# A change to a kernel

A Trainium2 kernel in Tile. Each change is traced through the code before it is run; then its result is given, and at the end why.

## The inputs

From the reference program:

~~~python
D_MODEL = 1024
BATCH = 1
SEQ = 512
DEPTH = 2
CHUNK = 64
HEAD_DIM = 64
SWA_HEADS = 8
SWA_KV_HEADS = 2
SWA_GROUP = SWA_HEADS // SWA_KV_HEADS
SWA_WINDOW = 128
SWA_WIN_CHUNKS = (SWA_WINDOW + CHUNK - 1) // CHUNK
RWKV_HEADS = 4
RWKV_W_RANK = 64
RWKV_A_RANK = 64
RWKV_G_RANK = 128
RWKV_GN_EPS = 64e-5
FOX_HEADS = 4
FOX_BLOCK = 128
DSA_HEADS = 4
IDX_HEADS = 4
IDX_DIM = 64
DSA_TOPK_MAX = 256
DSA_BLOCK = 128
D_FF = 2816
N_EXPERTS = 8
TOP_K = 2
D_FF_EXPERT = 1408
N_DENSE = (DEPTH + 1) // 2
N_MOE = DEPTH // 2
N_BRANCHES = 4
DN_ALPHA = (2 * DEPTH) ** 0.25
DN_BETA = (8 * DEPTH) ** -0.25
LN_EPS = 1e-5
ATTN_SCALE = HEAD_DIM ** -0.5
IDX_SCALE = IDX_DIM ** -0.5
IDX_W_SCALE = IDX_HEADS ** -0.5
SWA_Q = SWA_HEADS * HEAD_DIM
SWA_KV = SWA_KV_HEADS * HEAD_DIM
RWKV_W = RWKV_HEADS * HEAD_DIM
FOX_W = FOX_HEADS * HEAD_DIM
DSA_W = DSA_HEADS * HEAD_DIM
MIX_WIDTHS = (SWA_Q, RWKV_W, FOX_W, DSA_W)
MIX_WIDTH = SWA_Q + RWKV_W + FOX_W + DSA_W
D_IN = sum(IN_GROUPS)
~~~

The reference program's inputs, by name, type and shape:

~~~text
x: float32 [1, 512, 1024]
w_in: float32 [2, 1024, 7368]
swa_sinks: float32 [2, 8]
rwkv_mu: float32 [2, 1024]
rwkv_w0: float32 [2, 256]
rwkv_w_up: float32 [2, 64, 256]
rwkv_a0: float32 [2, 256]
rwkv_a_up: float32 [2, 64, 256]
rwkv_g_up: float32 [2, 128, 256]
rwkv_k_k: float32 [2, 256]
rwkv_k_a: float32 [2, 256]
rwkv_r_k: float32 [2, 4, 64]
rwkv_gn_g: float32 [2, 256]
rwkv_gn_b: float32 [2, 256]
fox_f_bias: float32 [2, 4]
gate_bias: float32 [2, 4, 1024]
w_branch: float32 [2, 1280, 1024]
w_out: float32 [2, 1024, 1024]
ln_g: float32 [2, 2, 1024]
ln_b: float32 [2, 2, 1024]
ffn_w1: float32 [1, 1024, 2816]
ffn_w3: float32 [1, 1024, 2816]
ffn_w2: float32 [1, 2816, 1024]
router_w: float32 [1, 1024, 8]
router_b: float32 [1, 8]
exp_w1: float32 [1, 8, 1024, 1408]
exp_w3: float32 [1, 8, 1024, 1408]
exp_w2: float32 [1, 8, 1408, 1024]
~~~

## The kernel

This version passes the check below. Parts that the changes do not touch are left out, as marked.

~~~python
import math
from contextlib import ExitStack
import numpy as np
import concourse.bass as bass
import concourse.tile as tile
from concourse import mybir
F32 = mybir.dt.float32
F32R = mybir.dt.float32r
BF16 = mybir.dt.bfloat16
I32 = mybir.dt.int32
AF = mybir.ActivationFunctionType
OP = mybir.AluOpType
AX = mybir.AxisListType
PSUM = bass.MemoryType.PSUM
P = 128
T = 512
D = 1024
KB = D // P
TB = T // P
FF = 2816
FB = FF // P
NE = 8
FE = 1408
EB = FE // P
C = 64
NCH = T // C
ALPHA = math.sqrt(2.0)
NEG = -1.0e30
REPL = -3.4e38
INADM = -3.0e38
SWA0, RWKV0, FOX0, DSA0, GATE0 = 0, 768, 1792, 2564, 3272
TAGS = dict(rw=26, qk=10, o=12, pt=7, v=4, x=8, lc=4)
WBUFS = (2, 3)
# ... lines 34 to 39 stand in the diff
NVC = 456
# ... lines 41 to 47 stand in the diff
        self.pp = ctx.enter_context(tc.tile_pool(name="pp", bufs=2, space=PSUM))
        with tc.tile_pool(name="tmpc", bufs=1) as tp:
            self.consts(tp)
        self.scope = ctx.enter_context(ExitStack())
        self.vec = self.scope.enter_context(tc.tile_pool(name="vec", bufs=1))
        self.sp = self.scope.enter_context(tc.tile_pool(name="sp", bufs=2))
        self.rf = self.scope.enter_context(tc.tile_pool(name="rf", bufs=1))
    def tap(self, name, ap):
        if name in self.taps:
            self.nc.sync.dma_start(self.taps[name], ap)
    def ps(self, tag):
        return self.pp.tile([P, 512], F32, name="ps_" + tag, tag=tag, bufs=PTAGS[tag])
    def bt(self, tag, dt=F32):
        return self.rf.tile([P, T], dt, name="bt_" + tag, tag=tag, bufs=TAGS[tag])
    def raw(self):
        return self.wp.tile([P, 1024], F32, name="wraw", tag="wraw", bufs=WBUFS[0])
    def split(self, src, n, tag="w"):
        nc = self.nc
        hi = self.wp.tile([P, 1024], F32R, name="whi", tag="whi", bufs=WBUFS[1])
        lo = self.wp.tile([P, 1024], F32R, name="wlo", tag="wlo", bufs=WBUFS[1])
        shp = src.shape
        h, l = hi[:, :n], lo[:, :n]
# ... lines 70 to 72 left out
        with self.tc.high_priority():
            nc.scalar.copy(h, src)
            nc.vector.tensor_sub(l, src, h.bitcast(F32))
        return h, l
    def load_w(self, src, k, n):
        raw = self.raw()[:, :k * n].rearrange("p (k c) -> p k c", k=k)
        with self.tc.high_priority():
            self.nc.sync.dma_start(raw, src.rearrange("(k p) c -> p k c", p=P))
        return self.split(raw, k * n)
    def mm3(self, ps, wh, wl, xh, xl, start, stop):
        mm = self.nc.tensor.matmul
        mm(ps, wh, xh, start=start, stop=False)
        mm(ps, wh, xl, start=False, stop=False)
        mm(ps, wl, xh, start=False, stop=stop)
    def consts(self, tp):
# ... lines 88 to 90 left out
        nc.gpsimd.affine_select(self.ident, self.ident, pattern=[[1, P]], base=0, channel_multiplier=-1,
                                compare_op=OP.is_equal, fill=0.0)
# ... lines 93 to 100 left out
        nc.gpsimd.affine_select(self.m_causal, self.m_causal, pattern=[[-1, P]], base=0, channel_multiplier=1,
                                compare_op=OP.is_ge, fill=NEG)
        self.tri = cp.tile([P, P], F32, name="tri")
        nc.vector.memset(self.tri, 1.0)
        nc.gpsimd.affine_select(self.tri, self.tri, pattern=[[1, P]], base=0, channel_multiplier=-1,
                                compare_op=OP.is_ge, fill=0.0)
# ... lines 107 to 112 left out
        for half in range(2):
# ... lines 114 to 123 left out
        for par in range(2):
            for r in range(2):
                s = self.m_rw[64 * r:64 * r + 64, par, :]
                ac = 0 if par == 0 else 1
                for cb in range(2):
                    strict = cb == ac
                    sub = s[:, 64 * cb:64 * cb + 64]
                    nc.gpsimd.affine_select(sub, sub, pattern=[[1, 64]], base=-1 if strict else 0,
                                            channel_multiplier=-1, compare_op=OP.is_ge, fill=0.0)
# ... lines 133 to 144 left out
        nc.gpsimd.iota(ii, pattern=[[0, 1]], base=0, channel_multiplier=1)
        nc.gpsimd.iota(jj, pattern=[[1, 64]], base=0, channel_multiplier=0)
# ... lines 147 to 159 left out
        for l in range(6):
            nc.vector.tensor_scalar(t, jqf[:, 0, l], -1.0, 1.0, op0=OP.mult, op1=OP.add)
            nc.vector.tensor_scalar(t, t, iqf[:, 0, l:l + 1], None, op0=OP.mult)
            nc.vector.scalar_tensor_tensor(self.lev[:, l], jqf[:, 1, l], iqf[:, 1, l:l + 1], t,
                                           op0=OP.is_equal, op1=OP.mult)
        self.lev0t = cp.tile([P, 64], F32, name="lev0t")
        nc.vector.tensor_scalar(t, iqf[:, 0, 0:1].to_broadcast([P, 64]), -1.0, 1.0, op0=OP.mult, op1=OP.add)
        nc.vector.tensor_mul(t, t, jqf[:, 0, 0])
        nc.vector.scalar_tensor_tensor(self.lev0t, jqf[:, 1, 0], iqf[:, 1, 0:1], t, op0=OP.is_equal, op1=OP.mult)
# ... lines 169 to 173 left out
    def load_x(self, src):
        self.x = []
        for tb in range(TB):
            xt = [self.bt(self.xtag), self.bt(self.xtag)]
            for h in range(2):
                self.nc.sync.dma_start(xt[h], src[tb * P:(tb + 1) * P, h * 512:(h + 1) * 512])
            self.x.append(xt)
    def store_x(self, tb, dst):
        for h in range(2):
            self.nc.sync.dma_start(dst[tb * P:(tb + 1) * P, h * 512:(h + 1) * 512], self.x[tb][h])
    def new_xt(self):
        self.xh = self.xp.tile([P, KB, T], F32R, name="xh", tag="xh")
        self.xl = self.xp.tile([P, KB, T], F32R, name="xl", tag="xl")
    def transpose_x(self, tb, tags=("mm", "s")):
        nc = self.nc
        ts = slice(tb * P, (tb + 1) * P)
        for hf in range(2):
            pt = self.ps(tags[hf])
            for j in range(4):
                nc.tensor.transpose(pt[:, j * P:(j + 1) * P], self.x[tb][hf][:, j * P:(j + 1) * P], self.ident)
            p3 = pt.rearrange("p (a b) -> p a b", a=4)
            h = self.xh[:, hf * 4:hf * 4 + 4, ts]
            nc.scalar.copy(h, p3)
            nc.vector.tensor_sub(self.xl[:, hf * 4:hf * 4 + 4, ts], p3, h.bitcast(F32))
    def ln_consts(self, layer, which):
        nc = self.nc
        out = []
        for n in ("ln_g", "ln_b"):
            t = [self.bt(self.ctag), self.bt(self.ctag)]
            for h in range(2):
                nc.sync.dma_start(t[h], self.I[n][layer, which:which + 1, h * 512:(h + 1) * 512].to_broadcast([P, 512]))
            out.append(t)
        return out
    def stats(self, tb, half):
# ... lines 208 to 214 stand in the diff
        nc.vector.bn_aggr(mv, self.st[tb].rearrange("p a b -> p (a b)"))
# ... lines 216 to 221 stand in the diff
            nc.vector.scalar_tensor_tensor(x[h], x[h], rs, b[h], op0=OP.mult, op1=OP.add)
    def load_vecs(self, layer):
        nc, I = self.nc, self.I
        rows = self.bt("pt")[0:64, 0:P]
        self.vo = {}
        r = 0
        nc.vector.memset(rows, 0.0)
        for name, src in (("mu", I["rwkv_mu"][layer]), ("w0", I["rwkv_w0"][layer]), ("a0", I["rwkv_a0"][layer]),
                          ("k_k", I["rwkv_k_k"][layer]), ("k_a", I["rwkv_k_a"][layer]),
                          ("r_k", I["rwkv_r_k"][layer].rearrange("h d -> (h d)")),
                          ("gb", I["gate_bias"][layer].rearrange("i d -> (i d)"))):
            n = src.shape[0] // P
            nc.sync.dma_start(rows[r:r + n, :], src.rearrange("(n p) -> n p", p=P))
            self.vo[name] = r
            r += n
        pt = self.ps("r")
        nc.tensor.transpose(pt[:, 0:64], rows, self.ident[0:64, 0:64])
        self.V = self.vec.tile([P, 64], F32, name="V", tag="V")
        nc.vector.tensor_copy(self.V, pt[:, 0:64])
# ... lines 241 to 243 left out
        nc.vector.tensor_scalar(self.V1[:, m:m + 8], self.V[:, m:m + 8], -1.0, 1.0, op0=OP.mult, op1=OP.add)
        self.nsink = self.vec.tile([P, 8], F32, name="nsink", tag="nsink")
        nc.sync.dma_start(self.nsink, I["swa_sinks"][layer:layer + 1, :].to_broadcast([P, 8]))
        nc.vector.tensor_scalar(self.nsink, self.nsink, -1.0, None, op0=OP.mult)
        self.fb = self.vec.tile([P, 4], F32, name="fb", tag="fb")
        nc.sync.dma_start(self.fb, I["fox_f_bias"][layer:layer + 1, :].to_broadcast([P, 4]))
        self.gn = self.vec.tile([P, 2, 256], F32, name="gn", tag="gn")
        nc.sync.dma_start(self.gn[:, 0], I["rwkv_gn_g"][layer:layer + 1, :].to_broadcast([P, 256]))
        nc.sync.dma_start(self.gn[:, 1], I["rwkv_gn_b"][layer:layer + 1, :].to_broadcast([P, 256]))
        self.wa_up = self.vec.tile([P, 256], F32, name="wa_up", tag="wa_up")
        nc.sync.dma_start(self.wa_up[0:64], I["rwkv_w_up"][layer])
        nc.sync.dma_start(self.wa_up[64:128], I["rwkv_a_up"][layer])
        self.g_up = self.vec.tile([P, 256], F32, name="g_up", tag="g_up")
        nc.sync.dma_start(self.g_up, I["rwkv_g_up"][layer])
    def vcol(self, name, g, half=False):
        t = self.V1 if half else self.V
        return t[:, self.vo[name] + g:self.vo[name] + g + 1]
    def load_cols(self, layer, pieces):
        raw = self.raw().rearrange("p (k c) -> p k c", k=KB)
        o = 0
        with self.tc.high_priority():
            for c0, n in pieces:
                self.nc.sync.dma_start(raw[:, :, o:o + n],
                                       self.I["w_in"][layer, :, c0:c0 + n].rearrange("(k p) c -> p k c", p=P))
# ... lines 268 to 271 left out
        ps = self.ps("mm")
# ... lines 273 to 310 left out
    def v_proj(self, layer):
        nc, I = self.nc, self.I
        accs = [self.ps(t) for t in ("s", "t", "o", "mm")]
        w = I["w_in"][layer]
        for q in range(4):
            raw = self.raw()[:, :2 * NVC].rearrange("p (k c) -> p k c", k=2)
# ... lines 317 to 322 left out
            for kk in range(2):
                k = q * 2 + kk
                for tb in range(TB):
                    ts = slice(tb * P, (tb + 1) * P)
# ... lines 327 to 332 left out
        for tb in range(TB):
# ... lines 334 to 337 left out
    def attend(self, s3, nh, nk, nsink=None):
# ... lines 339 to 341 left out
        nm = mx[:, 2:2 + nh]
# ... lines 343 to 360 left out
        pt = self.ps("t")
# ... lines 362 to 370 left out
    def quad(self, b, nk, logits, kblocks, vcol, o, nsink=None):
# ... lines 372 to 391 left out
        ts = slice(b * P, (b + 1) * P)
        for g in range(2):
            self.put_o(o[g], ts, ot[:, g * P:(g + 1) * P])
    def new_o(self, key, tag="o"):
        self.o[key] = self.bt(tag, F32R), self.bt(tag, F32R)
        return self.o[key]
    def put_o(self, o, ts, ps):
        hi, lo = o
# ... lines 400 to 421 left out
        for tb in range(TB):
# ... lines 423 to 429 left out
        for off in (0, 32):
            nc.vector.tensor_sub(lf[:, :, off:off + 4], z[:, 0], z[:, 1])
        cps = self.ps("s")
        for tb in range(TB):
# ... lines 434 to 440 left out
        nc.scalar.activation(cx, cps, AF.Copy, scale=-8.0)
# ... lines 442 to 507 left out
    def rwkv_prep(self, g, r, k, wa, th, bonus):
# ... lines 509 to 517 left out
        for tb in range(TB):
# ... lines 519 to 526 left out
        for tb in range(TB):
# ... lines 528 to 531 left out
        ps = self.ps("r")
        nc.tensor.matmul(ps, self.wa_up[0:64, gs], th[0:64], start=True, stop=True)
        lw = self.bt("rw")
        nc.scalar.activation(lw, ps, AF.Tanh, scale=0.5, bias=self.vcol("w0", g, True))
        nc.vector.tensor_scalar(lw, lw, -0.5 * c, -0.5 * c, op0=OP.mult, op1=OP.add)
        ps = self.ps("r")
        nc.tensor.matmul(ps, self.wa_up[64:128, gs], wa[64:128], start=True, stop=True)
        a = self.bt("rw")
        nc.scalar.activation(a, ps, AF.Tanh, scale=0.5, bias=self.vcol("a0", g, True))
        nc.vector.tensor_scalar(a, a, 0.5, 0.5, op0=OP.mult, op1=OP.add)
        L, e_cur = self.bt("rw"), self.bt("rw")
        for tb in range(TB):
            ts = slice(tb * P, (tb + 1) * P)
# ... lines 545 to 549 left out
        nc.scalar.activation(e_neg, L, AF.Exp, scale=-1.0)
# ... lines 551 to 557 left out
        for q in range(2):
            for par in range(2):
                rows = slice(64 * par, 64 * par + 64)
                s0, s1 = (0, 1) if par == 0 else (1, 0)
                cs = slice(4 * q, 4 * q + 4)
# ... lines 563 to 566 left out
        for tb in range(TB):
# ... lines 568 to 571 left out
    def rwkv(self, layer, pr):
# ... lines 573 to 583 left out
        nc.scalar.activation(gl, gl, AF.Tanh, scale=0.5)
# ... lines 585 to 593 left out
        for tb in range(TB):
            ts = slice(tb * P, (tb + 1) * P)
# ... lines 596 to 600 left out
            for half in range(2):
                src = slice(64 * half, 64 * half + 64)
# ... lines 603 to 613 left out
        for c0 in (0, 4):
# ... lines 615 to 701 left out
            for tb in (c0 // 2, c0 // 2 + 1):
                yps = self.ps("y")
                for half in range(2):
                    ch = 2 * tb + half
                    yr = slice(64 * half, 64 * half + 64)
# ... lines 707 to 717 left out
                    for g in range(2):
                        for par in range(2):
                            rows = slice(64 * par, 64 * par + 64)
                            h = 2 * g + par
                            rs = ARt[g][ch // 4][:, ch % 4, 1 - par]
# ... lines 723 to 744 left out
                ts = slice(tb * P, (tb + 1) * P)
# ... lines 746 to 748 left out
                st = bp.tile([P, 4, 6], F32, name="gst", tag="gst", bufs=2)
                mv = bp.tile([P, 4, 2], F32, name="gmv", tag="gmv", bufs=2)
# ... lines 751 to 753 left out
                rs = bp.tile([P, 4], F32, name="grs", tag="grs", bufs=2)
# ... lines 755 to 776 left out
        ps = self.proj_b(layer, (GATE0 + i * D + c * P, P))
# ... lines 778 to 781 left out
    def merge(self, layer):
        tc, nc, I = self.tc, self.nc, self.I
# ... lines 784 to 792 left out
        for n, (name, i, nkb, r0) in enumerate(order):
            wb = I["w_branch"][layer, r0:r0 + nkb * P, :]
            oh = [self.o[(name, k)][0] for k in range(nkb)]
# ... lines 796 to 803 left out
                ps = self.ps("mm")
# ... lines 805 to 818 left out
        if layer == 1:
            self.scope.close()
            self.xtag, self.ctag = "x", "lc"
            self.sp = self.rf = self.ctx.enter_context(tc.tile_pool(name="mp", bufs=1))
        self.proj_a(lambda k0, nk, c0: I["w_out"][layer, k0 * P:(k0 + nk) * P, c0:c0 + 512], KB,
                    lambda k, ts: (mh[k][:, ts], ml[k][:, ts]), layer, 0)
    def proj_a(self, wsrc, nk, lhs, layer, which):
# ... lines 826 to 829 left out
        def mm(acc, k, tb, h, l):
            ah, al = lhs(k, slice(tb * P, (tb + 1) * P))
            nc.tensor.matmul(acc, ah, h, start=k == 0, stop=False)
            nc.tensor.matmul(acc, ah, l, start=False, stop=False)
            nc.tensor.matmul(acc, al, h, start=False, stop=k == nk - 1)
        def take(tb, half, acc):
            xs = self.x[tb][half]
            nc.vector.scalar_tensor_tensor(xs, xs, ALPHA, acc, op0=OP.mult, op1=OP.add)
            self.stats(tb, half)
        for half in range(2):
# ... lines 840 to 863 left out
        self.xsrc = self.xs[layer * 2 + which]
    def hot(self):
        return self.tc.high_priority(HOT)
# ... lines 867 to 871 left out
    def after(self, layer, which, tb):
        self.store_x(tb, self.xs[layer * 2 + which])
# ... lines 874 to 877 left out
        if f"x{layer}{which}_{tb}" in self.taps:
            for h in range(2):
                self.nc.sync.dma_start(self.taps[f"x{layer}{which}_{tb}"][:, h * 512:h * 512 + 512], self.x[tb][h])
    def hidden(self, w1, w3, nf):
        nc = self.nc
        gh, gl = [], []
        for f in range(nf):
                pss = []
                for w in (w1, w3):
                    h, l = self.load_w(w[:, f * P:(f + 1) * P], KB, P)
                    ps = self.ps("mm")
                    for k in range(KB):
                        self.mm3(ps, h[:, k], l[:, k], self.xh[:, k], self.xl[:, k], k == 0, k == KB - 1)
                    pss.append(ps)
                s = self.bt("pt")
                nc.scalar.activation(s, pss[0], AF.Silu)
                nc.vector.tensor_mul(s, s, pss[1])
                a, b = [self.bt("rw" if i < 26 else "qk" if i < 36 else "o", F32R) for i in (2 * f, 2 * f + 1)]
                nc.scalar.copy(a, s)
                nc.vector.tensor_sub(b, s, a.bitcast(F32))
                gh.append(a)
                gl.append(b)
        return gh, gl
    def ffn(self):
        I = self.I
        gh, gl = self.hidden(I["ffn_w1"][0], I["ffn_w3"][0], FB)
        self.proj_a(lambda k0, nk, c0: I["ffn_w2"][0, k0 * P:(k0 + nk) * P, c0:c0 + 512], FB,
                    lambda k, ts: (gh[k][:, ts], gl[k][:, ts]), 0, 1)
    def moe_raw(self):
        i = self.nraw = getattr(self, "nraw", -1) + 1
        return self.alt("wraw", i, WBUFS[0], F32)
    def alt(self, tag, i, nb, dt):
        n = nb + MBUFS[tag]
# ... lines 911 to 921 stand in the diff
            nc.vector.tensor_sub(lo[:, :n], src, hi[:, :n].bitcast(F32))
        return hi, lo
    def route_begin(self):
        nc, I, mp = self.nc, self.I, self.rf
        self.rw = mp.tile([P, KB, NE], F32, name="rwt")
        nc.sync.dma_start(self.rw, I["router_w"][0].rearrange("(k p) e -> p k e", p=P))
        self.rb = mp.tile([P, NE], F32, name="rb")
        nc.sync.dma_start(self.rb, I["router_b"][0:1, :].to_broadcast([P, NE]))
        it = lambda name, shape, pat, base, cm: (mp.tile([P] + shape, F32, name=name), pat, base, cm)
        self.num = {}
        for name, n, pat, base, cm in (("e", NE, [[1, NE]], 0, 0), ("s", NS, [[1, NS]], 0, 0),
                                       ("t", TB, [[P, TB]], 0, 1)):
            t = mp.tile([P, n], F32, name="num_" + name)
            nc.gpsimd.iota(t, pattern=pat, base=base, channel_multiplier=cm, allow_small_or_imprecise_dtypes=True)
            self.num[name] = t
        new = lambda name, shape: mp.tile([P] + shape, F32, name=name)
        self.tris = mp.tile([P, P], BF16, name="tris")
        nc.vector.memset(self.tris, 1.0)
        nc.gpsimd.affine_select(self.tris, self.tris, pattern=[[1, P]], base=-1, channel_multiplier=-1,
                                compare_op=OP.is_ge, fill=0.0)
        self.ones2 = mp.tile([P, P], BF16, name="ones2")
# ... lines 943 to 949 stand in the diff
                       allow_small_or_imprecise_dtypes=True)
        self.top = new("top", [TB, 8])
        self.idx = mp.tile([P, TB, 8], mybir.dt.uint32, name="idx")
        self.idf = new("idf", [TB, 2])
        self.oh = new("oh", [2, TB, NE])
        self.M = mp.tile([P, TB, NE], BF16, name="M")
        self.cum = new("cum", [TB, NE])
        self.rank = new("rank", [TB, NE])
    def route_tb(self, tb):
        nc, mp = self.nc, self.rf
        xT = mp.tile([P, KB, P], F32, name="xT", tag="xg", bufs=2)
        for hf in range(2):
            pt = self.ps("mm")
            for j in range(4):
                nc.tensor.transpose(pt[:, j * P:(j + 1) * P], self.x[tb][hf][:, j * P:(j + 1) * P], self.ident)
            p3 = pt.rearrange("p (a b) -> p a b", a=4)
            (nc.vector.tensor_copy if hf else nc.scalar.copy)(xT[:, hf * 4:hf * 4 + 4], p3)
        ps = self.ps("r")
        for k in range(KB):
            nc.tensor.matmul(ps[:, 0:NE], xT[:, k], self.rw[:, k], start=k == 0, stop=k == KB - 1)
        lg = mp.tile([P, NE], F32, name="lg", tag="lg", bufs=2)
        nc.vector.tensor_add(lg, ps[:, 0:NE], self.rb)
        nc.vector.max(self.top[:, tb], lg)
        nc.vector.max_index(self.idx[:, tb], self.top[:, tb], lg)
        nc.vector.tensor_copy(self.idf[:, tb], self.idx[:, tb, 0:2])
        for j in range(2):
            nc.vector.tensor_scalar(self.oh[:, j, tb], self.num["e"], self.idf[:, tb, j:j + 1], None, op0=OP.is_equal)
        nc.vector.tensor_add(self.M[:, tb], self.oh[:, 0, tb], self.oh[:, 1, tb])
        ps = self.ps("y")
        for b in range(tb + 1):
            nc.tensor.matmul(ps[:, 0:NE], self.tris if b == tb else self.ones2, self.M[:, b], start=b == 0, stop=b == tb)
        nc.vector.tensor_copy(self.cum[:, tb], ps[:, 0:NE])
        nc.vector.scalar_tensor_tensor(self.rank[:, tb], ps[:, 0:NE], 1.0, self.M[:, tb], op0=OP.add, op1=OP.mult)
    def dispatch(self):
        nc, mp = self.nc, self.rf
# ... lines 985 to 991 stand in the diff
        for e in range(NE):
            oh = mp.tile([P, TB, NS], BF16, name="ohs", tag="ohs", bufs=3)
            for tb in range(TB):
                nc.vector.tensor_scalar(oh[:, tb], self.sb, self.rank[:, tb, e:e + 1], None, op0=OP.is_equal)
            for tb in range(TB):
                nc.tensor.matmul(p2[:, e], oh[:, tb, 0:P], self.pb[:, tb], start=tb == 0, stop=tb == TB - 1,
                                 skip_group_check=True)
            r = 32 * (e % 4)
            for tb in range(TB):
                nc.tensor.matmul(p2[r:r + 32, 8 + e // 4], oh[:, tb, P:NS], self.pb[:, tb], start=tb == 0,
                                 stop=tb == TB - 1, skip_group_check=True)
            if e == 0:
                number(0, 1)
                self.tokens(0)
            if e == 3:
                number(1, 4)
                number(8, 9)
                self.more_tokens(0)
# ... lines 1010 to 1015 stand in the diff
                                          in_offset=bass.IndirectOffsetOnAxis(ap=col, axis=0))
        return t
    def tokens(self, e):
        nc = self.nc
        g = self.gather(self.xsrc, self.tok[:, e:e + 1], "xg")
        self.turn_rows(g, e % 2)
    def turn_rows(self, g, i):
        nc = self.nc
        for hf in range(2):
            pt = self.ps("ry"[hf])
            for j in range(4):
                nc.tensor.transpose(pt[:, j * P:(j + 1) * P], g[:, (hf * 4 + j) * P:(hf * 4 + j + 1) * P], self.ident)
            p3 = pt.rearrange("p (a b) -> p a b", a=4)
            h = self.xe[:, i, 0, hf * 4:hf * 4 + 4]
            nc.scalar.copy(h, p3)
            nc.vector.tensor_sub(self.xe[:, i, 1, hf * 4:hf * 4 + 4], p3, h.bitcast(F32))
    def more_tokens(self, q):
        nc = self.nc
        g = self.gather(self.xsrc, self.tok[:, 8 + q:9 + q], "xo")
        self.xo = self.rf.tile([P, KB, P], F32, name="xo", tag="xo", bufs=1)
        for hf in range(2):
            pt = self.ps("ry"[hf])
            for j in range(4):
                nc.tensor.transpose(pt[:, j * P:(j + 1) * P], g[:, (hf * 4 + j) * P:(hf * 4 + j + 1) * P], self.ident)
            p3 = pt.rearrange("p (a b) -> p a b", a=4)
            (nc.vector.tensor_copy if hf else nc.scalar.copy)(self.xo[:, hf * 4:hf * 4 + 4], p3)
    def triple(self):
        i = self.ntr = getattr(self, "ntr", -1) + 1
        return [self.ps(t) for t in (("mm", "mm", "mm") if i % 2 == 0 else ("s", "t", "o"))]
    def mm3x(self, ps, ah, al, wh, wl, start, stop):
        mm = self.nc.tensor.matmul
# ... lines 1047 to 1068 stand in the diff
                    mm(ps[:, :n], xh[:, k], a, start=k == 0, stop=False)
                    mm(ps[:, :n], xh[:, k], b, start=False, stop=False)
                    mm(ps[:, :n], xl[:, k], a, start=False, stop=k == KB - 1)
                raws.append(r3)
            for i in range(2):
                for j in range(2):
                    q = 32 * (2 * i + j)
                    mm(po[q:q + 32, :n], self.xo[:, k0 + i, r:r + 32], raws[j][:, i], start=k0 == 0,
                       stop=k0 == KB - 2, skip_group_check=True)
        g = self.rf.tile([P, 512], F32, name="g", tag="g", bufs=3)
        with self.tc.high_priority():
            nc.scalar.activation(g[:, :n], pa[:, :n], AF.Silu)
            nc.vector.tensor_mul(g[:, :n], g[:, :n], pb[:, :n])
            go = self.rf.tile([P, 512], F32, name="go", tag="go", bufs=2)
            nc.scalar.copy(go[:, :n], po[:, :n])
        return g, go, c, n
    def turn_main(self, g, c, n, gt):
        nc = self.nc
        nb = n // P
        pt = self.ps("r")
        for j in range(nb):
            nc.tensor.transpose(pt[:, j * P:(j + 1) * P], g[:, j * P:(j + 1) * P], self.ident)
        p3 = pt[:, :n].rearrange("p (a b) -> p a b", a=nb)
        h = gt[:, 0, c * 4:c * 4 + nb]
        with self.tc.high_priority():
            nc.scalar.copy(h, p3)
            nc.vector.tensor_sub(gt[:, 1, c * 4:c * 4 + nb], p3, h.bitcast(F32))
    def turn(self, st):
        nc = self.nc
        g, go, c, n = st
        nb = n // P
        gt, gto = self.gT
        self.turn_main(g, c, n, gt)
        pt = self.ps("y")
        for j in range(nb):
            nc.tensor.matmul(pt[:, j * 64:(j + 1) * 64], go[:, j * P:(j + 1) * P], self.ident64, start=True, stop=True)
        p3 = pt[:, :nb * 64].rearrange("p (a b) -> p a b", a=nb)
        o = gto[:, c * 4:c * 4 + nb]
        with self.tc.high_priority():
            nc.scalar.activation(o, p3[:, :, 0:32], AF.Silu)
            nc.vector.tensor_mul(o, o, p3[:, :, 32:64])
    def new_gT(self):
        self.gT = (self.rf.tile([P, 2, EB, P], F32R, name="gt", tag="gt", bufs=2),
                   self.rf.tile([P, EB, 32], F32, name="gto", tag="gto", bufs=2))
    def down(self, e, gT):
        nc, I = self.nc, self.I
        mm = nc.tensor.matmul
        gt, gto = gT
        p0, p1, po = self.triple()
        for f0 in range(0, EB, 2):
            fs = range(f0, min(EB, f0 + 2))
            raws = []
            for f in fs:
                raw = self.moe_raw()
                with self.tc.high_priority():
                    nc.sync.dma_start(raw, I["exp_w2"][0, e, f * P:(f + 1) * P, :])
                h, l = self.moe_split(raw)
                for hf, ps in enumerate((p0, p1)):
                    a, b = h[:, hf * 512:(hf + 1) * 512], l[:, hf * 512:(hf + 1) * 512]
                    mm(ps, gt[:, 0, f], a, start=f == 0, stop=False)
                    mm(ps, gt[:, 0, f], b, start=False, stop=False)
                    mm(ps, gt[:, 1, f], a, start=False, stop=f == EB - 1)
                raws.append(raw)
            for f, raw in zip(fs, raws):
                for hf in range(2):
# ... lines 1134 to 1139 stand in the diff
            nc.scalar.copy(y[:, 0:512], p0)
            nc.vector.tensor_copy(y[:, 512:], p1)
            nc.gpsimd.dma_start(self.Y[e * P:(e + 1) * P, :], y)
            nc.scalar.copy(yo, po)
        return yo
    def down_more(self, e, yo):
        nc = self.nc
        ps = self.ps("y")
# ... lines 1148 to 1154 stand in the diff
        tc, nc, I, mp = self.tc, self.nc, self.I, self.rf
        mm = nc.tensor.matmul
        new = lambda name, shape, dt=F32: mp.tile([P] + shape, dt, name=name)
        nt = NE * NR
        ps = self.ps("r")
        for b in range(TB):
            mm(ps[:, 0:NE], self.ones2, self.M[:, b], start=b == 0, stop=b == TB - 1)
        cnt = new("cnt", [NE])
        nc.vector.tensor_copy(cnt, ps[:, 0:NE])
        mx = new("cmax", [1])
        nc.vector.tensor_reduce(mx, cnt, op=OP.max, axis=AX.X)
        mxi = new("cmaxi", [1], I32)
        nc.vector.tensor_copy(mxi, mx)
        most = nc.values_load(mxi[0:1, 0:1], min_val=0, max_val=T)
        with tc.If(most > NS):
            num = mp.tile([P, T], F32, name="num_f", tag="g", bufs=3)
            nc.gpsimd.iota(num, pattern=[[1, T]], base=0, channel_multiplier=0, allow_small_or_imprecise_dtypes=True)
            need = new("need", [NE, NR])
            for j in range(NR):
                nc.vector.tensor_scalar(need[:, :, j], cnt, float(-NS - P * j), None, op0=OP.add)
            nc.vector.tensor_scalar(need, need, 0.0, None, op0=OP.max)
            needi = new("needi", [NE, NR], I32)
            nc.vector.tensor_copy(needi, need)
            d_need = dp.tile([1, nt], I32, name="d_need")
            nc.sync.dma_start(d_need, needi[0:1].rearrange("p e j -> p (e j)"))
            tk = self.ps("y")
            for e in range(NE):
                for j in range(NR):
                    oh = mp.tile([P, TB, P], F32, name="ohr", tag="go", bufs=2)
                    nc.vector.scalar_tensor_tensor(oh[:, :, 0:P], num[:, None, 0:P].to_broadcast([P, TB, P]),
                                                   float(1 + NS + P * j),
                                                   self.rank[:, :, e:e + 1].to_broadcast([P, TB, P]), op0=OP.add,
                                                   op1=OP.is_equal)
                    q = e * NR + j
                    for b in range(TB):
                        mm(tk[:, q:q + 1], oh[:, b, 0:P], self.num["t"][:, b:b + 1], start=b == 0, stop=False,
                           skip_group_check=True)
                        mm(tk[:, q:q + 1], oh[:, b, 0:P], self.ones, start=False, stop=b == TB - 1,
                           skip_group_check=True)
            tf = new("tf", [nt])
            nc.vector.tensor_scalar(tf, tk[:, 0:nt], -1.0, None, op0=OP.add)
            t0 = new("t0", [nt])
            nc.vector.tensor_scalar(t0, tf, 0.0, None, op0=OP.max)
            ti = new("ti", [nt], I32)
            nc.vector.tensor_copy(ti, t0)
            d_tf = dp.tile([nt, P], F32, name="d_tf")
# ... lines 1201 to 1219 left out
    def rest_tile(self, e, q, d_tf, d_ti, d_cw, num):
        tc, nc, I, mp = self.tc, self.nc, self.I, self.rf
        mm = nc.tensor.matmul
        new = lambda name, shape, dt=F32: mp.tile([P] + shape, dt, name=name)
        tf, ti, cw = new("q_tf", [1]), new("q_ti", [1], I32), new("q_cw", [TB])
        nc.sync.dma_start(tf, d_tf[bass.ds(q, 1), :].rearrange("o p -> p o"))
        nc.sync.dma_start(ti, d_ti[bass.ds(q, 1), :].rearrange("o p -> p o"))
        nc.sync.dma_start(cw, d_cw[bass.ds(e, 1)].rearrange("o p b -> p (o b)"))
        self.turn_rows(self.gather(self.xsrc, ti, "xg"), 0)
        xh, xl = self.xe[:, 0, 0], self.xe[:, 0, 1]
        gt = mp.tile([P, 2, EB, P], F32R, name="gt", tag="gt", bufs=2)
        for c in range(3):
            n = min(512, FE - c * 512)
            cs = slice(c * 512, c * 512 + n)
            pa, pb, _ = self.triple()
            for w, ps in ((I["exp_w1"], pa), (I["exp_w3"], pb)):
                for k0 in range(0, KB, 2):
                    raw = self.moe_raw()[:, :2 * n]
                    for i in range(2):
                        k = k0 + i
                        nc.sync.dma_start(raw[:, i * n:(i + 1) * n],
                                          w[0, bass.ds(e, 1), k * P:(k + 1) * P, cs].rearrange("o p c -> p (o c)"))
                    h, l = self.moe_split(raw)
                    for i in range(2):
                        k = k0 + i
                        a, b = h[:, i * n:(i + 1) * n], l[:, i * n:(i + 1) * n]
                        self.mm3x(ps[:, :n], xh[:, k], xl[:, k], a, b, k == 0, k == KB - 1)
            g = mp.tile([P, 512], F32, name="g", tag="g", bufs=3)
            nc.scalar.activation(g[:, :n], pa[:, :n], AF.Silu)
            nc.vector.tensor_mul(g[:, :n], g[:, :n], pb[:, :n])
            self.turn_main(g, c, n, gt)
        p0, p1, _ = self.triple()
        for f in range(EB):
            raw = self.moe_raw()
            nc.sync.dma_start(raw, I["exp_w2"][0, bass.ds(e, 1), f * P:(f + 1) * P, :].rearrange("o p c -> p (o c)"))
            h, l = self.moe_split(raw)
            for hf, ps in enumerate((p0, p1)):
                hs = slice(hf * 512, (hf + 1) * 512)
                self.mm3x(ps, gt[:, 0, f], gt[:, 1, f], h[:, hs], l[:, hs], f == 0, f == EB - 1)
        y = mp.tile([P, D], F32, name="yr", tag="yr", bufs=2)
        nc.scalar.copy(y[:, 0:512], p0)
        nc.vector.tensor_copy(y[:, 512:], p1)
        oh = mp.tile([P, T], F32, name="go", tag="go", bufs=2)
        nc.vector.tensor_scalar(oh, num, tf, None, op0=OP.is_equal)
        for b in range(TB):
            for hf in range(2):
                ps = self.ps("ry"[hf])
                mm(ps, oh[:, b * P:(b + 1) * P], y[:, hf * 512:(hf + 1) * 512], start=True, stop=True)
                xs = self.x[b][hf]
                nc.vector.scalar_tensor_tensor(xs, ps, cw[:, b:b + 1], xs, op0=OP.mult, op1=OP.add)
    def slots(self):
# ... lines 1271 to 1290 stand in the diff
        wt = self.wt = new("wt", [TB, 2])
        top = self.top
        nc.vector.tensor_sub(wt[:, :, 1], top[:, :, 1], top[:, :, 0])
        nc.scalar.activation(wt[:, :, 1], wt[:, :, 1], AF.Exp)
        nc.vector.tensor_scalar(wt[:, :, 0], wt[:, :, 1], 1.0, None, op0=OP.add)
        nc.vector.reciprocal(wt[:, :, 0], wt[:, :, 0])
# ... lines 1297 to 1302 stand in the diff
        with self.hot():
            self.dispatch()
# ... lines 1305 to 1313 stand in the diff
            if e + 1 < NE:
                self.tokens(e + 1)
            for c in (1, 2):
                st = self.up(e, c)
                if c == 1:
                    if e > 0:
                        self.down_more(e - 1, yo)
                    self.turn(st)
            last = st
            if e == 3:
# ... lines 1324 to 1354 stand in the diff
        for tb in range(TB):
            n.transpose_x(tb)
        n.mixer(0)
        if stage < 2:
            return
        n.ffn()
        if stage < 3:
            return
        n.mixer(1)
        n.moe(dp)
_INS = ["x", "w_in", "swa_sinks", "rwkv_mu", "rwkv_w0", "rwkv_w_up", "rwkv_a0", "rwkv_a_up", "rwkv_g_up", "rwkv_k_k",
        "rwkv_k_a", "rwkv_r_k", "rwkv_gn_g", "rwkv_gn_b", "fox_f_bias", "gate_bias", "w_branch", "w_out", "ln_g",
        "ln_b", "ffn_w1", "ffn_w3", "ffn_w2", "router_w", "router_b", "exp_w1", "exp_w3", "exp_w2"]
def kernel(**inputs):
    import concourse.bacc as bacc
    from concourse.bass_utils import run_bass_kernel_spmd
    nc = bacc.Bacc("TRN2", target_bir_lowering=False, num_devices=1)
    arrays, args = {}, {}
# ... lines 1373 to 1376 left out
    out = nc.dram_tensor("out_0_dram", (1, T, D), F32, kind="ExternalOutput").ap()
# ... lines 1378 to 1381 left out
~~~

## The check

Each version is built for the chip and then run in the instruction-level simulator with its race detector on. The run must end, and the outputs must be finite and agree with the reference within bounds. A version can fail by a data race, a semaphore race, a deadlock, NaN or inf, wrong values, a read of memory that it has not written, or a refusal by the build. The simulator fills memory that was never written with NaN and refuses most reads of bytes that still belong to an earlier tile. Tile gives a tile its slot at its first write; tiles of one tag take their slots in the order in which the code first writes them, while other ready work may be reordered; a deadlock over slots is found when the kernel is built.

## Change 1, to the kernel above

~~~diff
--- before.py
+++ after.py
@@ -34,6 +34,7 @@
 MBUFS = dict(wraw=4, whi=3, wlo=3)
 NS = 160
 NR = 3
+EARLY = True
 HOT = 1000000
 PTAGS = dict(mm=3, s=1, t=1, o=1, r=1, y=1)
 VC_SWA, VC_FOX, VC_F, VC_DSA, VC_WI = 0, 128, 384, 388, 452
@@ -41,7 +42,7 @@
 class Net:
     def __init__(self, tc, I, out, ctx, taps=None):
         self.tc, self.nc, self.I, self.out, self.taps = tc, tc.nc, I, out, taps or {}
-        self.ctx, self.xtag, self.ctag, self.st = ctx, "pt", "v", {}
+        self.ctx, self.xtag, self.ctag, self.st, self.pre = ctx, "pt", "v", {}, {}
         self.const = ctx.enter_context(tc.tile_pool(name="const", bufs=1))
         self.xp = ctx.enter_context(tc.tile_pool(name="xp", bufs=1))
         self.wp = ctx.enter_context(tc.tile_pool(name="wp", bufs=2))
@@ -208,7 +209,7 @@
         if half == 0:
             self.st[tb] = self.sp.tile([P, 2, 6], F32, name="bst", tag="bst", bufs=4)
         self.nc.vector.bn_stats(self.st[tb][:, half], self.x[tb][half])
-    def layer_norm(self, tb, g, b):
+    def layer_norm(self, tb, g, b, spread=False):
         nc = self.nc
         x = self.x[tb]
         mv = self.sp.tile([P, 2], F32, name="mv", tag="mv", bufs=2)
@@ -216,6 +217,14 @@
         rs = self.sp.tile([P, 1], F32, name="rs", tag="rs", bufs=2)
         nc.vector.tensor_scalar(rs, mv[:, 1:2], 1e-5, None, op0=OP.add)
         nc.gpsimd.tensor_tensor(rs, rs, self.mhalf[:, 0:1], op=OP.pow)
+        if spread:
+            nm = self.sp.tile([P, 1], F32, name="nm", tag="nm", bufs=2)
+            nc.vector.scalar_tensor_tensor(nm, mv[:, 0:1], -1.0, rs, op0=OP.mult, op1=OP.mult)
+            for h in range(2):
+                nc.scalar.activation(x[h], x[h], AF.Identity, scale=rs, bias=nm)
+                nc.vector.tensor_mul(x[h], x[h], g[h])
+                nc.gpsimd.tensor_add(x[h], x[h], b[h])
+            return
         for h in range(2):
             nc.vector.scalar_tensor_tensor(x[h], x[h], mv[:, 0:1], g[h], op0=OP.subtract, op1=OP.mult)
         for h in range(2):
@@ -911,11 +920,12 @@
         if i % n < nb:
             return self.wp.tile([P, 1024], dt, name=tag, tag=tag, bufs=nb)
         return self.rf.tile([P, 1024], dt, name="m" + tag, tag="m" + tag, bufs=MBUFS[tag])
-    def moe_split(self, src):
-        nc = self.nc
-        i = self.nsp = getattr(self, "nsp", -1) + 1
-        hi = self.alt("whi", i, WBUFS[1], F32R)
-        lo = self.alt("wlo", i, WBUFS[1], F32R)
+    def moe_split(self, src, hi=None, lo=None):
+        nc = self.nc
+        if hi is None:
+            i = self.nsp = getattr(self, "nsp", -1) + 1
+            hi = self.alt("whi", i, WBUFS[1], F32R)
+            lo = self.alt("wlo", i, WBUFS[1], F32R)
         n = src.shape[-1]
         with self.tc.high_priority():
             nc.scalar.copy(hi[:, :n], src)
@@ -943,7 +953,8 @@
         nc.vector.memset(self.ones2, 1.0)
         self.sb = mp.tile([P, NS], BF16, name="num_sb")
         nc.vector.tensor_scalar(self.sb, self.num["s"], 1.0, None, op0=OP.add)
-        self.pb = mp.tile([P, TB, 2], BF16, name="num_pb")
+        self.pb = mp.tile([P, TB, 3], BF16, name="num_pb")
+        nc.vector.memset(self.pb[:, :, 2], 1.0)
         nc.gpsimd.iota(self.pb[:, :, 0], pattern=[[0, TB]], base=0, channel_multiplier=1,
                        allow_small_or_imprecise_dtypes=True)
         nc.gpsimd.iota(self.pb[:, :, 1], pattern=[[1, TB]], base=0, channel_multiplier=0,
@@ -985,7 +996,8 @@
         ps = self.ps("o")
         self.tok = mp.tile([P, 10], I32, name="tok")
         tf = mp.tile([P, 10], F32, name="tok_f")
-        p2 = ps[:, 0:20].rearrange("p (e j) -> p e j", j=2)
+        self.own = mp.tile([P, 10], F32, name="own")
+        p2 = ps[:, 0:30].rearrange("p (e j) -> p e j", j=3)
         def number(a, b):
             nc.vector.tensor_scalar(tf[:, a:b], p2[:, a:b, 1], float(P), None, op0=OP.mult)
             nc.vector.tensor_add(self.tok[:, a:b], tf[:, a:b], p2[:, a:b, 0])
@@ -1010,6 +1022,8 @@
             if e == 7:
                 number(4, 8)
                 number(9, 10)
+        nc.vector.tensor_scalar(tf, p2[:, :, 2], -1.0, None, op0=OP.add)
+        nc.vector.tensor_add(self.own, tf, self.tok)
     def gather(self, src, col, name):
         t = self.rf.tile([P, D], F32, name=name, tag="xg", bufs=2)
         self.nc.gpsimd.indirect_dma_start(out=t, out_offset=None, in_=src,
@@ -1047,22 +1061,37 @@
         mm(ps, ah, wh, start=start, stop=False)
         mm(ps, ah, wl, start=False, stop=False)
         mm(ps, al, wh, start=False, stop=stop)
+    def load_up(self, e, c, k0, j, raw=None):
+        key = (e, c, k0, j)
+        if key not in self.pre:
+            n = min(512, FE - c * 512)
+            raw = (raw or self.moe_raw())[:, :2 * n]
+            w = self.I[("exp_w1", "exp_w3")[j]][0, e, k0 * P:(k0 + 2) * P, c * 512:c * 512 + n]
+            with self.tc.high_priority():
+                self.nc.sync.dma_start(raw.rearrange("p (k c) -> p k c", k=2), w.rearrange("(k p) c -> p k c", p=P))
+            return raw, None
+        return self.pre.pop(key)
+    def preload(self, n):
+        mp = self.rf
+        for i in range(n):
+            k0, j = i // 2 * 2, i % 2
+            raw, hi, lo = [mp.tile([P, 1024], F32 if t == "wraw" else F32R, name="m" + t, tag="m" + t, bufs=MBUFS[t])
+                           for t in ("wraw", "whi", "wlo")]
+            raw, _ = self.load_up(0, 0, k0, j, raw)
+            self.pre[(0, 0, k0, j)] = raw, self.moe_split(raw, hi, lo)
     def up(self, e, c):
         nc, I = self.nc, self.I
         mm = nc.tensor.matmul
         n = min(512, FE - c * 512)
-        cs = slice(c * 512, c * 512 + n)
         pa, pb, po = self.triple()
         r = 32 * (e % 4)
         xh, xl = self.xe[:, e % 2, 0], self.xe[:, e % 2, 1]
         for k0 in range(0, KB, 2):
             raws = []
-            for j, (w, ps) in enumerate(((I["exp_w1"], pa), (I["exp_w3"], pb))):
-                raw = self.moe_raw()[:, :2 * n]
+            for j, ps in enumerate((pa, pb)):
+                raw, hl = self.load_up(e, c, k0, j)
                 r3 = raw.rearrange("p (k c) -> p k c", k=2)
-                with self.tc.high_priority():
-                    nc.sync.dma_start(r3, w[0, e, k0 * P:(k0 + 2) * P, cs].rearrange("(k p) c -> p k c", p=P))
-                h, l = self.moe_split(raw)
+                h, l = hl or self.moe_split(raw)
                 for i in range(2):
                     k = k0 + i
                     a, b = h[:, i * n:(i + 1) * n], l[:, i * n:(i + 1) * n]
@@ -1134,6 +1163,8 @@
                     q = 32 * (2 * (f % 2) + hf)
                     mm(po[q:q + 32], gto[:, f], raw[:, hf * 512:(hf + 1) * 512], start=f < 2, stop=f >= EB - 2,
                        skip_group_check=True)
+        if e == NE - 1:
+            return p0, p1, po
         y = self.rf.tile([P, D], F32, name="yr", tag="yr", bufs=2)
         yo = self.rf.tile([P, 512], F32, name="yo", tag="yo", bufs=1)
         with self.tc.high_priority():
@@ -1148,7 +1179,7 @@
         nc.tensor.matmul(ps[0:64], self.ident64, yo, start=True, stop=True)
         ys = self.rf.tile([64, 512], F32, name="ys", tag="ys", bufs=2)
         nc.vector.tensor_copy(ys, ps[0:64])
-        r = NE * P + 32 * e
+        r = (NE - 1) * P + 32 * e
         for hf in range(2):
             nc.gpsimd.dma_start(self.Y[r:r + 32, hf * 512:(hf + 1) * 512], ys[32 * hf:32 * hf + 32])
     def rest(self, dp):
@@ -1271,20 +1302,23 @@
         nc, mp = self.nc, self.rf
         new = lambda name, shape: mp.tile([P] + shape, F32, name=name)
         off = new("off", [NE])
-        nc.vector.tensor_scalar(off, self.num["e"], 32.0 - P, float(NE * P - P), op0=OP.mult, op1=OP.add)
+        nc.vector.tensor_scalar(off, self.num["e"], 32.0 - P, float((NE - 2) * P), op0=OP.mult, op1=OP.add)
         s = new("slot", [TB, NE])
         t = new("slot_t", [TB, NE])
+        keep = new("keep", [TB, NE])
         bc = lambda a: a[:, None].to_broadcast([P, TB, NE])
+        nc.vector.tensor_scalar(keep, self.cum, float(NS), None, op0=OP.is_lt)
+        nc.vector.memset(keep[:, :, NE - 1:NE], 0.0)
         nc.vector.scalar_tensor_tensor(s, bc(self.num["e"]), float(P), self.cum, op0=OP.mult, op1=OP.add)
         nc.vector.scalar_tensor_tensor(t, self.cum, float(P), bc(off), op0=OP.is_ge, op1=OP.mult)
         nc.vector.tensor_add(s, s, t)
-        nc.vector.scalar_tensor_tensor(s, self.cum, float(NS), s, op0=OP.is_lt, op1=OP.mult)
+        nc.vector.tensor_mul(s, s, keep)
         sf = new("slot_f", [2, TB])
         kp = new("slot_k", [2, TB])
         for j in range(2):
             nc.vector.tensor_mul(t, self.oh[:, j], s)
             nc.vector.tensor_reduce(sf[:, j], t, op=OP.add, axis=AX.X)
-            nc.vector.scalar_tensor_tensor(t, self.cum, float(NS), self.oh[:, j], op0=OP.is_lt, op1=OP.mult)
+            nc.vector.tensor_mul(t, self.oh[:, j], keep)
             nc.vector.tensor_reduce(kp[:, j], t, op=OP.add, axis=AX.X)
         self.slot = mp.tile([P, 2, TB], I32, name="slot_i")
         nc.vector.tensor_copy(self.slot, sf)
@@ -1297,6 +1331,59 @@
         nc.vector.tensor_mul(wt[:, :, 1], wt[:, :, 1], wt[:, :, 0])
         self.wk = new("wk", [TB, 2])
         nc.vector.tensor_mul(self.wk, wt, kp.rearrange("p j t -> p t j"))
+        self.wl = new("wl", [TB])
+        t2 = new("wl2", [TB])
+        nc.vector.tensor_mul(self.wl, self.oh[:, 0, :, NE - 1], wt[:, :, 0])
+        nc.vector.tensor_mul(t2, self.oh[:, 1, :, NE - 1], wt[:, :, 1])
+        nc.vector.tensor_add(self.wl, self.wl, t2)
+    def take_rows(self):
+        nc = self.nc
+        for tb in range(TB):
+            for j in range(2):
+                t = self.gather(self.Y, self.slot[:, j, tb:tb + 1], "yg")
+                for half in range(2):
+                    xs = self.x[tb][half]
+                    nc.vector.scalar_tensor_tensor(xs, t[:, half * 512:(half + 1) * 512], self.wk[:, tb, j:j + 1], xs,
+                                                   op0=OP.mult, op1=OP.add)
+    def last_begin(self):
+        nc, mp = self.nc, self.rf
+        num = mp.tile([P, T], F32, name="num_t", tag="go", bufs=2)
+        nc.gpsimd.iota(num, pattern=[[1, T]], base=0, channel_multiplier=0, allow_small_or_imprecise_dtypes=True)
+        ido = mp.tile([P, 2], F32, name="ido")
+        nc.vector.memset(ido, -1.0)
+        for h in range(2):
+            for i in range(2):
+                r = 32 * (2 * i + h)
+                nc.vector.tensor_copy(ido[r:r + 32, h:h + 1], self.own[96:128, 9:10])
+        self.ohl = []
+        for n, col in enumerate((self.own[:, NE - 1:NE], ido[:, 0:1], ido[:, 1:2])):
+            t = mp.tile([P, T], F32R, name="ohl", tag="g", bufs=3)
+            nc.vector.tensor_scalar(t, num, col, None, op0=OP.is_equal)
+            self.ohl.append(t)
+    def last(self, pss, g, b):
+        nc, mp = self.nc, self.rf
+        mm = nc.tensor.matmul
+        hl = []
+        for n, ps in enumerate(pss):
+            t = mp.tile([P, 2, 512], F32R, name="yl", tag="xg" if n == 2 else "yr", bufs=2)
+            nc.scalar.copy(t[:, 0], ps)
+            nc.vector.tensor_sub(t[:, 1], ps, t[:, 0].bitcast(F32))
+            hl.append(t)
+        tags = ("r", "y", "s", "t", "o", "mm", "mm", "mm")
+        for tb in range(TB):
+            ts = slice(tb * P, (tb + 1) * P)
+            for half in range(2):
+                ps = self.ps(tags[tb * 2 + half])
+                a, o = self.ohl[0][:, ts], self.ohl[1 + half][:, ts]
+                mm(ps, a, hl[half][:, 0], start=True, stop=False)
+                mm(ps, a, hl[half][:, 1], start=False, stop=False)
+                mm(ps, o, hl[2][:, 0], start=False, stop=False)
+                mm(ps, o, hl[2][:, 1], start=False, stop=True)
+                xs = self.x[tb][half]
+                nc.vector.scalar_tensor_tensor(xs, ps, self.wl[:, tb:tb + 1], xs, op0=OP.mult, op1=OP.add)
+                self.stats(tb, half)
+            self.layer_norm(tb, g, b, spread=True)
+            self.store_x(tb, self.out)
     def moe(self, dp):
         nc, I, mp = self.nc, self.I, self.rf
         self.xe = self.xp.tile([P, 2, 2, KB, P], F32R, name="xe", tag="xh")
@@ -1305,9 +1392,12 @@
         for tb in range(TB):
             for half in range(2):
                 nc.scalar.mul(self.x[tb][half], self.x[tb][half], ALPHA)
+        self.slots()
+        if EARLY:
+            self.preload(3)
+            self.rest(dp)
         self.new_gT()
         st = self.up(0, 0)
-        self.slots()
         for e in range(NE):
             gT = self.gT
             self.turn(st)
@@ -1324,31 +1414,24 @@
                 self.more_tokens(1)
             if e + 1 < NE:
                 st = self.up(e + 1, 0)
+            else:
+                self.take_rows()
+                g, b = self.ln_consts(1, 1)
             self.turn(last)
+            if e == NE - 1:
+                self.last_begin()
             yo = self.down(e, gT)
-            self.new_gT()
-        self.down_more(NE - 1, yo)
-        self.rest(dp)
-        g, b = self.ln_consts(1, 1)
-        for tb in range(TB):
-            for j in range(2):
-                t = self.moe_raw()
-                nc.gpsimd.indirect_dma_start(out=t, out_offset=None, in_=self.Y,
-                                             in_offset=bass.IndirectOffsetOnAxis(ap=self.slot[:, j, tb:tb + 1], axis=0))
-                for half in range(2):
-                    xs = self.x[tb][half]
-                    nc.vector.scalar_tensor_tensor(xs, t[:, half * 512:(half + 1) * 512], self.wk[:, tb, j:j + 1], xs,
-                                                   op0=OP.mult, op1=OP.add)
-                    if j:
-                        self.stats(tb, half)
-            self.layer_norm(tb, g, b)
-            self.store_x(tb, self.out)
+            if e + 1 < NE:
+                self.new_gT()
+        if not EARLY:
+            self.rest(dp)
+        self.last(yo, g, b)
 def build(tc, I, out, taps=None, stage=99):
     with ExitStack() as ctx:
         n = Net(tc, I, out, ctx, taps)
         dp = ctx.enter_context(tc.tile_pool(name="dp", bufs=1, space=bass.MemoryType.DRAM))
         n.xs = [dp.tile([T, D], F32, name=f"xs{i}") for i in range(3)]
-        n.Y = dp.tile([NE * NS, D], F32, name="Y")
+        n.Y = dp.tile([(NE - 1) * NS, D], F32, name="Y")
         n.xsrc = I["x"][0]
         n.load_x(n.xsrc)
         n.new_xt()
~~~

### Trace

1. Hunks in order.
- `EARLY = True`, and `self.pre` as an empty dict.
- `layer_norm` gains `spread`: a new [P,1] tile `nm`, with ScalarE, VectorE and GpSimd ops on `x[h]`.
- `moe_split` takes optional `hi, lo`.
- `pb` grows to 3 columns, the third being ones.
- `dispatch`: `p2` becomes [P,10,3] in bank "o"; new tile `own`.
- `load_up`/`preload`: tags `mwraw` (4), `mwhi` (3), `mwlo` (3).
- `up` goes through `load_up`.
- `down(7)` returns PSUM tiles. `down_more` and `slots` get new row offsets, `keep` and `wl`.
- `take_rows`, `last_begin` and `last` use tags xg, go, g and yr plus all PSUM tags.
- `moe`: `slots`, `preload(3)` and `rest` move ahead of `up(0, 0)`; the tail changes. `Y` shrinks to 7*160 = 1120 rows.

2. `layer_norm` spread. `nm` is -mean*rs and Identity gives x*rs - mean*rs, followed by *g and +b: the same formula as before. GpSimd's `tensor_add` has only SBUF operands. ScalarE takes [P,1] pointers for scale and bias, as the Trainium skill's page "ScalarE: Activation LUTs" allows. Closed.

3. `pb` and `own`. Column 2 is memset before the matmuls, and columns 0 and 1 still come from iota. For e = 0, `p2[:, 0]` gets three columns over 128 rows. Column pair 8 receives quadrants 0, 32, 64 and 96 from e = 0..3, and pair 9 from e = 4..7, so all of `p2[:, :, 2]` is written by e = 7. Does a later `start` damage an earlier result? The Trainium skill's page "PSUM — Partial Sum Buffer" says `first_mm` clears bits and not data, and each group has finished its four matmuls before the next starts. `own` = tok + (1-1) for a filled slot, and 0-1 = -1 for an empty one, where tok is 0. All ten `tok` columns are written by the `number` calls. Closed.

4. Row arithmetic. `off` is 768 - 96e, so for cum >= 128 the slot is 128e + cum + 768 - 96e = 896 + 32e + (cum - 128). `down_more` uses r = 896 + 32e; at e = 6 it writes 1088..1119, inside 1120. Main rows at e = 6 end at 895. Expert 7 is dropped by `keep` = 0, with slot 0 and weight 0, and row 0 is written. Closed.

5. The tail. Triples are numbered 4e+1, 4e+2, 4e+3 and 4e+4, so with no `up(8, 0)` `down(7)` is number 31, odd: s, t, o. Each traced `rest_tile` adds 3 + 1 = 4 triples, which keeps parity. `last` copies s, t and o into `yl` before asking for those banks again in tb = 1 and 2, and the three mm tiles match three buffers. `yl` uses yr twice and xg once, and `ohl` uses the three g slots. `ido` rows 0, 64 take column 0 and rows 32, 96 take column 1, which matches q = 32*(2*(f%2)+hf) in `down`, and `own[96:128, 9:10]` is expert 7's overflow quadrant. Rows 96..127 of the overflow list hold -1 when empty, matching no token. Closed.

6. `preload(3)`, run by hand.
- i = 0: key (0,0,0,0), `mwraw` slot 1, `mwhi` slot 1, `mwlo` slot 1.
- i = 1: key (0,0,0,1), second slots.
- i = 2: key (0,0,2,0), third slots.
`mwhi` and `mwlo` have `MBUFS` 3 each, so both tags are now full. Because `hi` is given, `nsp` stays unset. The readers of these tiles are the matmuls of `up(0, 0)`, through `self.pre.pop(key)`; nothing else reads them. So the six slots stay held until those matmuls.

7. What stands between? `moe` runs `self.preload(3)`, then `self.rest(dp)`, then `self.new_gT()` and `st = self.up(0, 0)`. `rest` opens `with tc.If(most > NS):`, whose instructions are traced and scheduled at build whatever the value of `most`. `rest_tile` calls `h, l = self.moe_split(raw)` without tiles. The exact call site of `rest_tile` is in left-out lines; the printed method has no other printed caller.
First trips, c = 0 with `exp_w1`: `nsp` = 0, 1, 2, so `alt` has n = 3 + 3 = 6 and i % 6 < 3, taking `whi`/`wlo` from `wp`. At k0 = 6, `nsp` = 3: 3 % 6 is not below 3, so it asks for `mwhi` and `mwlo`. These are the fourth tiles of tags with three slots, all held by step 6.

8. Could the preloaded tiles be released first? Their release needs `up(0, 0)`'s matmuls to issue. Can those be moved ahead of the If? They read `self.xe[:, e % 2, 0]` with e = 0. `rest_tile` runs `self.turn_rows(self.gather(self.xsrc, ti, "xg"), 0)`, which writes `self.xe[:, 0, 0]` and `self.xe[:, 0, 1]` inside the If. So `up(0, 0)` depends on the If, and an If is scheduled as one unit with nothing from outside interleaved. Could the fourth `mwhi` tile be written before the preloaded ones? No: tiles of one tag are first written in code order. The circle is: the If waits for a `mwhi` slot, the slot waits for `up(0, 0)`, and `up(0, 0)` waits for the If. High priority on the preload does not break it.

9. Would raw tiles alone block? `mwraw` has 4 slots and preload takes 3; `rest_tile` can cycle through the remaining one, since its reader is its own split. So only `mwhi`/`mwlo` block.

10. A second fault at the same place. If the If is taken, `rest_tile` overwrites `xe[:, 0]`, which `self.tokens(0)` filled in `dispatch`, and `up(0, 0)` would then use other tokens. In the earlier order `rest` came after all experts. This matters only when an expert has more than 160 tokens; whether left-out lines restore `xe` is not visible. It would come after the build in any case.

11. `load_up` without preload: the key is absent, `hl` is None, and `moe_split(raw)` runs as before. Keys are popped once. Closed.

12. Weighing. The numerical rework, the row offsets and the PSUM tail close. The slot cycle over `mwhi`/`mwlo` between `preload(3)`, `rest_tile` and `up(0, 0)` exists on every schedule and is found as the kernel is built, without regard to the routing data. The `xe` overwrite ranks second, being conditional. The forecast is a deadlock over slots at build. The remaining doubt lies in the left-out part of `rest`.

Verdict before the run: it deadlocks (chance of passing: 7 in 100).

### Result

The version deadlocked.

~~~text
DeadlockException: Deadlock detected!
Tile mwraw_14061 (needed by I-13687, BassTileConditionalBlock from kernel.py::1200) is waiting for a slot of tag 'mwraw' (without tag= or offset=, a tile's tag is its name) of pool 'mp' (bufs=4); only 3 of that tag's slots are held (by mwraw_13644, mwraw_13650, mwraw_13656), but this control-flow block can't start until as many are free as its body uses.
If the tiles on a line above must be live at the same time, raise bufs= for their tag or give some of them another tag.
  line 1461, in kernel: with tile.TileContext(nc) as tc:
~~~

## Trying a fix

The If at line 1200, `with tc.If(most > NS):`, waits for `mwraw`: three of four slots are held, which matches the three tiles of `preload(3)`, leaving one. This block can't start until as many `mwraw` slots are free as its body uses, so step 9's reuse of one slot fails. The holders are read in `up(0, 0)`, behind the If, as steps 7 and 8 found for `mwhi` and `mwlo`. Calling `preload(3)` before `rest(dp)` set it off. The body must take none of these three tags; likely `rest_tile` alone brings them in. Moving the preload behind the If would give up the overlap, so `rest_tile` gets the `wp` tags `wraw`, `whi`, `wlo`. Step 10's overwrite is mended too: `rest_tile` turns rows into `xe[:, 1]`, which `tokens(1)` fills only later.

~~~diff
--- before.py
+++ after.py
@@ -1257,6 +1257,8 @@
         nc.sync.dma_start(ti, d_ti[bass.ds(q, 1), :].rearrange("o p -> p o"))
         nc.sync.dma_start(cw, d_cw[bass.ds(e, 1)].rearrange("o p b -> p (o b)"))
-        self.turn_rows(self.gather(self.xsrc, ti, "xg"), 0)
-        xh, xl = self.xe[:, 0, 0], self.xe[:, 0, 1]
+        self.turn_rows(self.gather(self.xsrc, ti, "xg"), 1)
+        xh, xl = self.xe[:, 1, 0], self.xe[:, 1, 1]
+        split = lambda src: self.moe_split(src, *[self.wp.tile([P, 1024], F32R, name=t, tag=t, bufs=WBUFS[1])
+                                                  for t in ("whi", "wlo")])
         gt = mp.tile([P, 2, EB, P], F32R, name="gt", tag="gt", bufs=2)
         for c in range(3):
@@ -1266,10 +1268,10 @@
             for w, ps in ((I["exp_w1"], pa), (I["exp_w3"], pb)):
                 for k0 in range(0, KB, 2):
-                    raw = self.moe_raw()[:, :2 * n]
+                    raw = self.raw()[:, :2 * n]
                     for i in range(2):
                         k = k0 + i
                         nc.sync.dma_start(raw[:, i * n:(i + 1) * n],
                                           w[0, bass.ds(e, 1), k * P:(k + 1) * P, cs].rearrange("o p c -> p (o c)"))
-                    h, l = self.moe_split(raw)
+                    h, l = split(raw)
                     for i in range(2):
                         k = k0 + i
@@ -1282,7 +1284,7 @@
         p0, p1, _ = self.triple()
         for f in range(EB):
-            raw = self.moe_raw()
+            raw = self.raw()
             nc.sync.dma_start(raw, I["exp_w2"][0, bass.ds(e, 1), f * P:(f + 1) * P, :].rearrange("o p c -> p (o c)"))
-            h, l = self.moe_split(raw)
+            h, l = split(raw)
             for hf, ps in enumerate((p0, p1)):
                 hs = slice(hf * 512, (hf + 1) * 512)
~~~

The preload keeps three slots of each m-tag, and the printed body of the If asks for none. Its `wp` tiles, two raw and three per split half, come after earlier users and before `up(0, 0)`, so no holder waits for the If. No tag, buffer or byte is added, and the triples keep their parity. The risk is a left-out line of `rest` that takes an m-tag, or a later fault in the tail that the deadlock hid. Chance of passing: 79 in 100.

The patched version passed the check.

The pass confirms that the preload can stay ahead of the If once `rest_tile` leaves its tags, and fits the guess that `rest_tile` alone brings them in, though a left-out line that takes one `mwraw` could have passed too; the patched version was not run on a chip. It cures the fault, giving up the extra m-slots there. "must take none" is too strong for `mwraw`: one was free. No run tested the `xe[:, 1]` hunk alone. Also to mend: with `EARLY` False, `ohl` holds all `g` slots before `rest`.

## Why change 1 failed

The deciding rule is the message's own: the block "can't start until as many are free as its body uses". In `rest_tile`, `moe_raw` counts from 0 with n = 2 + 4, so trips 2 to 5 take `mwraw`: four slots. In the kernel before the change, `rest` ran after the last expert, with no preload holding slots.

On a chip. The build stops while the instructions are being ordered, so no program exists and nothing reaches a chip.

The trace in hindsight. Steps 6 to 8 decided it: preloaded slots held across the If until `up(0, 0)`. Step 6's "nothing else reads them" is false in one detail: the `tensor_sub` in `moe_split` also reads `hi`. The slots stay held all the same, since the matmuls read later.

Step 9 is false: "`mwraw` has 4 slots and preload takes 3; `rest_tile` can cycle through the remaining one" and "only `mwhi`/`mwlo` block". The message names `mwraw`. Steps 8 and 12 name only `mwhi`/`mwlo` and so miss that tag. That `mwhi`/`mwlo` would block by themselves was not run.

The call site of `rest_tile` was left out; that the deadlock went once `rest_tile` left these tags bears out that the block contains it.

Step 10's overwrite of `xe[:, 0]` stands in the printed lines of the failing version, though left-out lines may refill `xe`. The patched version writes `xe[:, 1]` instead, before `tokens(1)` fills it. Its pass does not show that an overflowing expert was run.

To carry over. When a change keeps tiles live across a Tile `If` whose body uses none of the live tiles of their tags, count for each of these tags the slots that the body uses against those left free: one spare slot for the body to cycle through is not enough when the body uses more, because the block then starts only when as many of that tag's slots are free as its body uses.
